# A change to a kernel

A Trainium2 kernel in Tile. Each change is traced through the code before it is run; then its result is given, and at the end why.

## The inputs

From the reference program:

~~~python
D_MODEL = 2048
BATCH = 1
SEQ = 1024
DEPTH = 1
GMLP_CHUNK = 128
GMLP_GROUPS = 4
GMLP_GROUP_DIM = 128
GMLP_WIDTH = GMLP_GROUPS * GMLP_GROUP_DIM
DN_HEADS = 8
DN_HEAD_DIM = 128
DN_WIDTH = DN_HEADS * DN_HEAD_DIM
DN_CONV = 4
DN_CHUNK = 64
XA_HEADS = 4
XA_HEAD_DIM = 128
XA_WIDTH = XA_HEADS * XA_HEAD_DIM
N_MEM = 256
MIX_WIDTH = GMLP_WIDTH + DN_WIDTH + XA_WIDTH
EPS = 1e-6
SEG_WIDTHS = (GMLP_WIDTH, GMLP_WIDTH, GMLP_WIDTH,
              DN_WIDTH, DN_WIDTH, DN_WIDTH, DN_WIDTH, DN_HEADS, DN_HEADS,
              XA_WIDTH, XA_WIDTH)
IN_WIDTH = sum(SEG_WIDTHS)
SPLIT_POINTS = tuple(sum(SEG_WIDTHS[:i + 1]) for i in range(len(SEG_WIDTHS) - 1))
kernel_name = "hybrid_gmlp_gated_deltanet_memxattn_block"
_drawn_inputs = setup_inputs
def setup_inputs(seed: int = 0) -> dict:
    key = jax.random.key(seed)
    ks = jax.random.split(key, 16)
    f32 = jnp.float32
    nrm = lambda k_, shp: jax.random.normal(k_, shp, f32)
    x = nrm(ks[0], (BATCH, SEQ, D_MODEL))
    mem = nrm(ks[1], (BATCH, N_MEM, D_MODEL))
    ln_g = 1.0 + 0.1 * nrm(ks[2], (DEPTH, D_MODEL))
    w_in = nrm(ks[3], (DEPTH, D_MODEL, IN_WIDTH)) * D_MODEL ** -0.5
    gmlp_ln_g = 1.0 + 0.1 * nrm(ks[4], (DEPTH, GMLP_WIDTH))
    gmlp_ln_b = 0.1 * nrm(ks[5], (DEPTH, GMLP_WIDTH))
    gmlp_ws = nrm(ks[6], (DEPTH, GMLP_GROUPS, GMLP_CHUNK, GMLP_CHUNK)) * GMLP_CHUNK ** -0.5
    gmlp_bs = 1.0 + 0.1 * nrm(ks[7], (DEPTH, GMLP_GROUPS, GMLP_CHUNK))
    conv_w = nrm(ks[8], (DEPTH, DN_CONV, 3 * DN_WIDTH)) * DN_CONV ** -0.5
    dn_a_log = jnp.log(jax.random.uniform(ks[9], (DEPTH, DN_HEADS), f32, minval=1.0, maxval=16.0))
    dt = jnp.exp(jax.random.uniform(ks[10], (DEPTH, DN_HEADS), f32,
                                    minval=math.log(1e-3), maxval=math.log(1e-1)))
    dn_dt_bias = dt + jnp.log(-jnp.expm1(-dt))
    dn_norm_g = 1.0 + 0.1 * nrm(ks[11], (DEPTH, DN_HEAD_DIM))
    mem_norm_g = 1.0 + 0.1 * nrm(ks[12], (DEPTH, D_MODEL))
    w_mem_kv = nrm(ks[13], (DEPTH, D_MODEL, 2 * XA_WIDTH)) * D_MODEL ** -0.5
    w_out = nrm(ks[14], (DEPTH, MIX_WIDTH, D_MODEL)) * MIX_WIDTH ** -0.5
    final_g = 1.0 + 0.1 * nrm(ks[15], (D_MODEL,))
    return {"x": x, "mem": mem, "ln_g": ln_g, "w_in": w_in,
            "gmlp_ln_g": gmlp_ln_g, "gmlp_ln_b": gmlp_ln_b, "gmlp_ws": gmlp_ws, "gmlp_bs": gmlp_bs,
            "conv_w": conv_w, "dn_a_log": dn_a_log, "dn_dt_bias": dn_dt_bias, "dn_norm_g": dn_norm_g,
            "mem_norm_g": mem_norm_g, "w_mem_kv": w_mem_kv, "w_out": w_out, "final_g": final_g}
def setup_inputs(seed=0):
    import zlib
    import numpy as np
    out = dict(_drawn_inputs(seed))
    spreads = {}
    factors = {'gmlp_ln_g': 4.471,
     'gmlp_ln_b': 4.129,
     'gmlp_bs': 3.209,
     'mem_norm_g': 8.0,
     'dn_norm_g': 3.029}
    for name, (base, spread) in spreads.items():
        noise = np.random.default_rng([zlib.crc32(name.encode()), seed]).standard_normal(out[name].shape)
        drawn = base * np.exp(spread * noise) if base else spread * noise
        out[name] = __import__('jax').numpy.asarray(drawn.astype(out[name].dtype))
    for name, factor in factors.items():
        out[name] = (out[name] * factor).astype(out[name].dtype)
    return out
~~~

## The kernel

This version passes the check below. Parts that the changes do not touch are left out, as marked.

~~~python
import heapq
import math
from contextlib import ExitStack, contextmanager
import concourse.bass as bass
import concourse.tile as tile
from concourse import mybir
from concourse._compat import with_exitstack
F32 = mybir.dt.float32
F32R = mybir.dt.float32r
AF = mybir.ActivationFunctionType
ALU = mybir.AluOpType
AX = mybir.AxisListType
PSUM = bass.MemoryType.PSUM
DRAM = bass.MemoryType.DRAM
P = 128
D = 2048
KT = D // P
NQ = 4
SEQ = 1024
HT = 512
NT = HT // P
NMEM = 256
GW, DW, XW = 512, 1024, 512
NG, NH, NX = 4, 8, 4
EPS = 1e-6
C_U, C_V, C_Z = 0, GW, 2 * GW
C_Q = 3 * GW
C_K = C_Q + DW
C_DV = C_K + DW
C_DZ = C_DV + DW
C_AB = C_DZ + DW
C_CQ = C_AB + 2 * NH
C_CZ = C_CQ + XW
KP = 4
NEG = -1.0e30
GELU_C = math.sqrt(2.0 / math.pi)
GELU_A = 0.044715
# ... lines 38 to 40 left out
class Engine:
    def __init__(self, plan, eng, ns):
        self.plan, self.eng, self.ns = plan, eng, ns
    def __getattr__(self, name):
        fn = getattr(self.ns, name)
        return lambda *a, **k: self.plan.add(self.eng, name, fn, a, k)
class Plan:
    SEEN = {"pe": 55.0, "act": 35.0, "dve": 35.0, "pool": 78.0, "sp": 60.0}
    SLACK = 600.0
    OVERLAP = {"pe": 0.0, "act": 90.0, "dve": 80.0, "pool": 50.0, "sp": 0.0}
    DMA_RATE = 300.0
    DMA_FIXED = 1600.0
    SWITCH = 300.0
    def __init__(self, nc):
        self.ops = []
        self.seen = {}
        self.heir = {}
        self.users = {}
        self.cls = 5.0
        self.gate = None
        self.bundle = None
        self.pe = Engine(self, "pe", nc.tensor)
        self.act = Engine(self, "act", nc.scalar)
        self.dve = Engine(self, "dve", nc.vector)
        self.pool = Engine(self, "pool", nc.gpsimd)
        self.sp = Engine(self, "sp", nc.sync)
    @contextmanager
    def rank(self, cls):
        old, self.cls = self.cls, cls
        yield
        self.cls = old
    @contextmanager
    def behind(self, op):
        old, self.gate = self.gate, op
        yield
        self.gate = old
    @contextmanager
    def together(self):
        self.bundle = []
        yield
        self.bundle = None
    def region(self, ap):
        name = ap.tensor.name
        step = list(ap.ap)
        if ap.space == PSUM:
            return name, 0, P, 1
        if ap.space == DRAM:
            return name, 0, 1, 1
        p0 = ap.offset // step[0][0]
        lo = ap.offset % step[0][0]
        at = {0}
        for s, n in step[1:-1]:
            at = {b + s * i for b in at for i in range(n)}
        s, n = step[-1]
        mask = 0
        for b in at:
            b0, b1 = (lo + b) >> 5, (lo + b + s * (n - 1)) >> 5
            mask |= ((1 << (b1 - b0 + 1)) - 1) << b0
        return name, p0, p0 + step[0][1], mask
    def add(self, eng, name, fn, args, kw):
        o = Op()
        o.eng, o.fn, o.args, o.kw, o.cls, o.idx = eng, fn, args, kw, self.cls, len(self.ops)
        o.succ, o.n, o.ready = [], 0, 0.0
        outs, ins = [], []
        for i, a in enumerate(args):
            if hasattr(a, "tensor"):
                (outs if i == 0 else ins).append(a)
        for key, a in kw.items():
            if hasattr(a, "tensor"):
                (outs if key in ("out", "accum_out") else ins).append(a)
        self.price(o, name, outs, ins)
        deps = set()
        if self.gate is not None:
            deps.add(self.gate)
        for write, aps in ((False, ins), (True, outs)):
            for ap in aps:
                key, p0, p1, mask = self.region(ap)
                log = self.seen.setdefault(key, [])
                keep = []
                for e in log:
                    q0, q1, m, w, op = e
                    if p0 < q1 and q0 < p1 and mask & m:
                        if (write or w) and op is not o:
                            deps.add(op)
                        if write and p0 <= q0 and q1 <= p1 and not m & ~mask:
                            continue
                    keep.append(e)
                keep.append((p0, p1, mask, write, o))
                self.seen[key] = keep
                if key in self.users:
                    self.users[key].append(o)
                    if write:
                        deps.update(self.users.get(self.heir[key], ()))
        o.lead, o.tail = o, []
        if eng == "pe" and self.bundle is not None:
            if self.bundle:
                o.lead = self.bundle[0]
                o.lead.tail.append(o)
            self.bundle.append(o)
        for d in deps:
            if d.lead is not o.lead and o.lead not in d.succ:
                d.succ.append(o.lead)
                o.lead.n += 1
        self.ops.append(o)
        return o
    def price(self, o, name, outs, ins):
# ... lines 147 to 181 left out
    def issue(self):
        free = dict.fromkeys(self.SEEN, 0.0)
        soon = {e: [] for e in free}
        now = {e: [] for e in free}
        held = {"dve": 0.0, "pool": 0.0}
        dma = 0.0
        for o in self.ops:
            if o.n == 0 and o.lead is o:
                heapq.heappush(soon[o.eng], (0.0, o.idx))
        left = len(self.ops)
        while left:
            best = None
            for e in free:
                if now[e]:
                    t = free[e]
                elif soon[e]:
                    t = max(free[e], soon[e][0][0])
                else:
                    continue
                if best is None or t < best[0]:
                    best = (t, e)
            t, e = best
            while soon[e] and soon[e][0][0] <= t:
                i = heapq.heappop(soon[e])[1]
                heapq.heappush(now[e], (self.ops[i].cls, i))
            head = self.ops[heapq.heappop(now[e])[1]]
            for o in (head, *head.tail):
                t = max(t, free[e])
                o.at = t
                left -= 1
                if o.lock:
                    t = max(t, held["pool" if e == "dve" else "dve"])
                end = t + o.cost
                if o.lock:
                    held[e] = end
                free[e] = end - min(self.OVERLAP[e], 0.5 * o.cost)
                done = end + o.lat
                if o.nbytes:
                    dma = max(dma, end) + o.nbytes / self.DMA_RATE
                    done = dma + self.DMA_FIXED + o.lat
                for s in o.succ:
                    if s.eng != e or o.nbytes:
                        when = done + self.SEEN[s.eng] + (self.SLACK if s.eng == "pe" else 0.0)
                    elif e == "pe":
                        when = free[e]
                    else:
                        when = end + 34.0
                    s.ready = max(s.ready, when)
                    s.n -= 1
                    if s.n == 0:
                        heapq.heappush(soon[s.eng], (s.ready, s.idx))
            if head.tail:
                free[e] += self.SWITCH
        self.ops.sort(key=lambda o: (o.at, o.idx))
        for o in self.ops:
            o.fn(*o.args, **o.kw)
@with_exitstack
def kernel_body(
# ... lines 240 to 254 left out
    w_mem_kv: bass.AP,
    w_out: bass.AP,
    final_g: bass.AP,
    out: bass.AP,
):
    nc = tc.nc
    x, mem, w_in, out = x[0], mem[0], w_in[0], out[0]
    w_mem_kv, w_out, conv_w = w_mem_kv[0], w_out[0], conv_w[0]
    sb = ctx.enter_context(tc.tile_pool(name="sb", bufs=1))
    ps = ctx.enter_context(tc.tile_pool(name="ps", bufs=1, space=PSUM))
    dr = ctx.enter_context(tc.tile_pool(name="dr", bufs=1, space=DRAM))
    R = Plan(nc)
    V, S, G, PE, Q = R.dve, R.act, R.pool, R.pe, R.sp
    rank, behind = R.rank, R.behind
    def C(shape, name, dt=F32):
        return sb.tile(list(shape), dt, name=name, tag=name)[:]
    def DT(shape, name):
        return dr.tile(list(shape), F32, name=name, tag=name)[:]
    class Ring:
        def __init__(self, tag, n, shape, pool=sb, dt=F32):
            self.bufs = [pool.tile(list(shape), dt, name=f"{tag}{i}", tag=f"{tag}{i}")[:] for i in range(n)]
            self.i = 0
        def __call__(self):
            self.i += 1
            return self.bufs[(self.i - 1) % len(self.bufs)]
    class Slots:
        def __init__(self, tag, n, shape):
            self.tag, self.n, self.shape, self.names = tag, n, list(shape), []
        def __call__(self, dt=F32):
            i = len(self.names)
            t = sb.tile(self.shape, dt, name=f"{self.tag}_{i}", tag=self.tag, bufs=self.n)[:]
            self.names.append(t.tensor.name)
            R.users[t.tensor.name] = []
            R.heir[t.tensor.name] = self.names[i - self.n] if i >= self.n else None
            return t
    def bc(ap, n):
        return ap.unsqueeze(ap.ndim).to_broadcast(list(ap.shape) + [n])
    def rep(ap, n):
        return ap.unsqueeze(1).to_broadcast([ap.shape[0], n, ap.shape[1]])
    def tok(ap):
        return ap.rearrange("p (t c) -> p t c", c=P)
    ahq = [C([P, NT, 4, P], f"ahi{q}", F32R) for q in range(NQ)]
    alq = [C([P, NT, 4, P], f"alo{q}", F32R) for q in range(NQ)]
    ahi = [ahq[k // 4][:, :, k % 4] for k in range(KT)]
    alo = [alq[k // 4][:, :, k % 4] for k in range(KT)]
    wraw = Ring("wraw", 2, [P, 2 * HT])
    whi = Ring("whi", 2, [P, 2 * HT], dt=F32R)
    wlo = Ring("wlo", 2, [P, 2 * HT], dt=F32R)
    kvraw = [*wraw.bufs]
    kvhi, kvlo = [*whi.bufs], [*wlo.bufs]
    for r in (wraw, whi, wlo):
        r.bufs = [b[:, i * HT : (i + 1) * HT] for b in r.bufs for i in range(2)]
    whi.bufs.append(C([P, HT], "whi4", F32R))
    wlo.bufs.append(C([P, HT], "wlo4", F32R))
    ring = {t: Slots(t, 4, [P, HT]) for t in ("kT", "qT", "vs", "kd", "ai")}
    ring |= {t: Slots(t, 2, [P, 2 * HT]) for t in ("inv", "gt")}
    ring["ut"] = Ring("ut", 2, [P, 2 * HT])
    ring["zg"] = Ring("zg", 4, [P, HT])
    ring["E"] = Ring("E", 2, [P, HT])
    ring["tn"] = Ring("tn", 4, [P, HT])
    ring["xr"] = Ring("xr", 2, [P, HT + 3])
    ring["hs"] = Ring("hs", 4, [P, 10, NT])
    jk = C([P, HT], "jk")
    small = Ring("small", 8, [P, 8])
    acc = [ps.tile([P, HT], F32, name=f"acc{i}", tag=f"acc{i}")[:] for i in range(4)]
    dnr = Ring("dn", 4, [P, HT], pool=ps)
    turn = {"acc": 0, "tp": 0, "dn": 0}
    def main_bank():
        turn["acc"] += 1
        return acc[turn["acc"] % 2]
    def tpb():
        turn["tp"] += 1
        return acc[2 + turn["tp"] % 2]
    ident, ones, utri, mneg = (C([P, P], n) for n in ("ident", "ones", "utri", "mneg"))
    G.memset(ident, 0.0)
    G.affine_select(out=ident, in_=ident, compare_op=ALU.not_equal, fill=1.0, base=0,
                    pattern=[[-1, P]], channel_multiplier=1)
    G.memset(ones, 1.0)
    mhalf = C([P, 8], "mhalf")
    G.memset(mhalf, -0.5)
    def rsqrt_to(o, a):
        with rank(1):
            G.tensor_tensor(out=o, in0=a, in1=mhalf[:, : a.shape[1]], op=ALU.pow)
    def split_to(hi, lo, src, eng):
        S.copy(hi, src)
        eng.tensor_tensor(out=lo, in0=src, in1=hi, op=ALU.subtract)
    def raw_piece(src, cls=4):
        raw = wraw()
        v = raw if src.ndim == 2 else raw.rearrange("p (k c) -> p k c", k=src.shape[1])
        with rank(cls):
            Q.dma_start(v, src)
        return raw
    def split_piece(raw, eng):
        hi, lo = whi(), wlo()
        with rank(2):
            split_to(hi, lo, raw, eng)
        return hi, lo
    def w_piece(src, eng=None):
        return split_piece(raw_piece(src), eng or V)
    marks = []
    def mm(a, lhs, rhs, start, stop):
        with rank(9):
            return PE.matmul(a, lhs, rhs, start=start, stop=stop)
    def triple(a, l, r, start, stop):
        mm(a, l[0], r[0], start, False)
        mm(a, l[0], r[1], False, False)
        return mm(a, l[1], r[0], False, stop)
# ... lines 362 to 376 left out
    def ahl(k):
        return ahi[k], alo[k]
    def row_scale(xq):
        s = small()
        for c in range(4):
            S.activation(jk, xq[c], AF.Square, accum_out=s[:, c : c + 1])
        V.tensor_reduce(s[:, 4:5], s[:, 0:4], axis=AX.X, op=ALU.add)
        V.tensor_scalar(s[:, 4:5], s[:, 4:5], 1.0 / D, EPS, op0=ALU.mult, op1=ALU.add)
        rsqrt_to(s[:, 5:6], s[:, 4:5])
        return s[:, 5:6]
    def row_tiles(tag):
        if tag in ("inv", "gt", "ut"):
            return [b[:, i * HT : (i + 1) * HT] for b in (ring[tag](), ring[tag]()) for i in range(2)]
        return [ring[tag]() for _ in range(4)]
    gb = [ring["zg"]() for _ in range(4)]
    kvraw += [ring["ut"]() for _ in range(2)]
    mem_rows = [row_tiles("kT"), row_tiles("qT")]
    x_rows = {}
    def load_mem(q):
        for mt in range(2):
            Q.dma_start(mem_rows[mt][q], mem[mt * P : (mt + 1) * P, q * HT : (q + 1) * HT])
    def load_kv(k):
        Q.dma_start(kvraw[k % 4], w_mem_kv[k * P : (k + 1) * P])
    def load_x(tt, tag, after=(None,) * 4):
        x_rows[tt] = row_tiles(tag)
        for c in range(4):
            with behind(after[c] or R.gate):
                Q.dma_start(x_rows[tt][c], x[tt * P : (tt + 1) * P, c * HT : (c + 1) * HT])
# ... lines 405 to 419 left out
    def spare():
        turn["dn"] = 1 - turn["dn"]
        return flip[turn["dn"]]
# ... lines 423 to 427 left out
    def spread_mem(q):
        h, l = (ring[t](F32R).rearrange("p (k n) -> p k n", k=4) for t in ("gt", "inv"))
        for mt in range(2):
            tp = spare()
            for k in range(4):
                PE.transpose(tp[:, k * P : (k + 1) * P], mem_rows[mt][q][:, k * P : (k + 1) * P], ident)
            sl = slice(mt * P, (mt + 1) * P)
            with rank(2):
                split_to(h[:, :, sl], l[:, :, sl], tok(tp), V)
        return h, l
    def spread_gain(c, pt):
        PE.matmul(pt, ones[0:1], gb[c][0:1], start=True, stop=True)
        with rank(3):
            S.copy(gb[c], pt)
    def prep(tt, put, bank):
        xq = x_rows[tt]
        r = row_scale(xq)
        for q in range(NQ):
            V.scalar_tensor_tensor(xq[q], xq[q], r, gb[q], op0=ALU.mult, op1=ALU.mult)
            tp = bank()
            for k in range(4):
                PE.transpose(tp[:, k * P : (k + 1) * P], xq[q][:, k * P : (k + 1) * P], ident)
            put(q, tok(tp))
    def put0(tt):
        def put(q, tp):
            split_to(ahq[q][:, tt], alq[q][:, tt], tp, V)
        return put
# ... lines 455 to 465 left out
        hi, lo = kvhi[k % 2], kvlo[k % 2]
# ... lines 467 to 510 left out
        S.activation(t[0], va[mt], AF.Copy, scale=rm[mt])
        V.scalar_tensor_tensor(t[1], va[mt], rm[mt], t[0], op0=ALU.mult, op1=ALU.subtract)
# ... lines 513 to 522 left out
    R.gate = kvmark[-1]
    G.affine_select(out=utri, in_=ones, compare_op=ALU.is_ge, fill=0.0, base=0,
                    pattern=[[1, P]], channel_multiplier=-1)
    G.memset(mneg, 0.0)
    G.affine_select(out=mneg, in_=mneg, compare_op=ALU.is_ge, fill=NEG, base=0,
                    pattern=[[1, P]], channel_multiplier=-1)
# ... lines 529 to 548 left out
    V.tensor_scalar(col2[:, 8:9], pt[:, 8:9], 0.5, None, op0=ALU.mult)
    abf = ring["E"]()[:, 0 : KT * 16].rearrange("p (k c) -> p k c", c=16)
    Q.dma_start(abf, w_in[:, C_AB : C_AB + 16].rearrange("(k p) c -> p k c", p=P))
    abw = C([P, KT * 32 + 96], "abw", F32R)
    V.tensor_scalar(abw[:, KT * 32 :], ident[:, 0:96], 0.0, None, op0=ALU.mult)
    abv = abw[:, 0 : KT * 32].rearrange("p (k c) -> p k c", c=32)
    S.copy(abv[:, :, 0:16], abf)
    V.tensor_tensor(out=abv[:, :, 16:32], in0=abf, in1=abv[:, :, 0:16], op=ALU.subtract)
    halo = C([P, 24, 3], "halo")
    G.memset(halo, 0.0)
    st = [C([P, P], f"st{h}") for h in range(NH)]
    for h in range(NH):
        G.memset(st[h], 0.0)
    tblk = C([P, 2 * NT, 64], "tblk")
    G.memset(tblk[0:64], 0.0)
    for u in ring["ut"].bufs:
        G.memset(u, 0.0)
    wsT = [C([P, P], f"wsT{g}") for g in range(NG)]
    bt = [C([P, P], f"bt{g}") for g in range(NG)]
    bsb = ring["E"]()
    Q.dma_start(bsb[0:1], gmlp_bs[0:1].rearrange("o g t -> o (g t)"))
    tp = dnr()
    PE.matmul(tp, ones[0:1], bsb[0:1], start=True, stop=True)
    V.tensor_scalar(bsb, tp, 0.25, None, op0=ALU.mult)
    wt = tok(ring["E"]())
    Q.dma_start(wt, gmlp_ws[0].rearrange("g t s -> t g s"))
    tp = dnr()
    for g in range(NG):
        PE.transpose(tp[:, g * P : (g + 1) * P], wt[:, g], ident)
    for g in range(NG):
        V.tensor_tensor(out=wsT[g], in0=tp[:, g * P : (g + 1) * P], in1=utri, op=ALU.mult)
    tp = dnr()
    for g in range(NG):
        sl = slice(g * P, (g + 1) * P)
        PE.matmul(tp[:, sl], ones, wsT[g], start=True, stop=True)
        V.scalar_tensor_tensor(bt[g], tp[:, sl], col2[:, 4 + g : 5 + g], bsb[:, sl], op0=ALU.mult, op1=ALU.add)
    R.gate = None
    mix_d = [[DT([P, HT], f"mixd{h}_{k}") for k in range(KT)] for h in range(2)]
    hT_d = DT([KT, P, HT], "hTd")
    wide = [acc[2], acc[3], acc[0], acc[1]]
    def put1(tt):
        def put(q, tp):
            t = ring["tn"]()
            S.copy(t, tp.rearrange("p t c -> p (t c)"))
            Q.dma_start(hT_d[4 * q : 4 * q + 4, :, tt * P : (tt + 1) * P].rearrange("k p n -> p k n"), tok(t))
        return put
    def refill(src, k, eng, raw=None):
        if raw is None:
            raw = wraw()
        Q.dma_start(raw, src[k])
        split_to(ahi[k], alo[k], tok(raw), eng)
    def wide_banks():
        i = turn["acc"] % 2
        return [acc[2], acc[3], acc[1 - i], acc[i]]
    def half(hf):
        def project(c0):
            return proj(w_in, c0, ahl)
        def store_mix(k, t):
            Q.dma_start(mix_d[hf][k], t)
        def tanh_gate(a, o):
            t = ring["tn"]()
            with rank(1):
                S.activation(t, a, AF.Tanh, scale=0.5)
                V.scalar_tensor_tensor(o, t, 1.0, a, op0=ALU.add, op1=ALU.mult)
        def to_tokens(src):
            tp = tpb()
            for tt in range(NT):
                PE.transpose(tp[:, tt * P : (tt + 1) * P], src[:, tt * P : (tt + 1) * P], ident)
            return tok(tp)
        def gelu2(a, o):
            t = ring["tn"]()
            with rank(1):
                S.copy(o, a)
                S.activation(t, a, AF.Square)
            V.scalar_tensor_tensor(t, t, 1.0 / GELU_A, o, op0=ALU.add, op1=ALU.mult)
            S.activation(t, t, AF.Tanh, scale=GELU_A * GELU_C)
            V.scalar_tensor_tensor(o, t, 1.0, o, op0=ALU.add, op1=ALU.mult)
        vk = [ring[tag]() for tag in ("ai", "ai", "kd", "kd")]
        aa = wide_banks()
        for k in range(KT):
            if hf == 1:
                refill(hT_d, k, V)
            w = w_piece(w_in[k * P : (k + 1) * P, C_V : C_V + GW])
            for tt in (2, 3, 0, 1) if k == KT - 1 else range(NT):
                triple(aa[tt], (ahi[k][:, tt], alo[k][:, tt]), w, k == 0, k == KT - 1)
        for tt in (2, 3, 0, 1):
            gelu2(aa[tt], vk[tt])
        for tt in range(NT):
            s = small()
            V.bn_stats(s[:, 0:6], vk[tt])
            m = small()
            V.bn_aggr(m[:, 0:2], s[:, 0:6])
            V.tensor_scalar(m[:, 1:2], m[:, 1:2], 4.0 * EPS, None, op0=ALU.add)
            rsqrt_to(m[:, 2:3], m[:, 1:2])
            V.tensor_scalar(vk[tt], vk[tt], m[:, 0:1], m[:, 2:3], op0=ALU.subtract, op1=ALU.mult)
        for g in range(NG):
            u = ring["qT"]()
            gelu2(project(C_U + g * P), u)
            if hf == 0:
                with behind(marks[-4]):
                    load_x(NT + g, ("inv", "gt")[g % 2])
                    prep(NT + g, put1(g), tpb)
            z = ring["kT"]()
            tanh_gate(project(C_Z + g * P), z)
            V.tensor_tensor(out=z, in0=z, in1=u, op=ALU.mult)
            d = tpb()
            for tt in range(NT):
                PE.matmul(d[:, tt * P : (tt + 1) * P], vk[tt][:, g * P : (g + 1) * P], wsT[g],
                          start=True, stop=True)
            V.scalar_tensor_tensor(tok(u), tok(d), col2[:, g : g + 1], rep(bt[g], NT), op0=ALU.mult, op1=ALU.add)
            V.tensor_tensor(out=u, in0=u, in1=z, op=ALU.mult)
            store_mix(g, u)
        sm = 1.0 / math.sqrt(P)
        mkT, mv = [], []
        for i in range(NX // 2):
            for j, (tag, to) in enumerate((("gt", mkT), ("inv", mv))):
                t = ring[tag](F32R).rearrange("p (h s m) -> p h s m", h=2, s=2)
                G.dma_start(t, kv_d[j, 2 * i : 2 * i + 2].rearrange("h p s m -> p h s m"))
                to += [t[:, 0], t[:, 1]]
        for h in range(NX):
            cq = [ring["kT"](F32R) for _ in range(2)]
            with rank(1):
                split_to(*cq, project(C_CQ + h * P), V)
            pT = [[ring[tag](F32R) for tag in ("vs", "kd")] for _ in range(2)]
            for t2 in range(2):
                d = tpb()
# ... lines 675 to 696 left out
                for m in range(2):
                    sl = slice(t2 * 2 * P, (t2 + 1) * 2 * P)
                    split_to(pT[m][0][:, sl], pT[m][1][:, sl], tp[:, 2 * m * P : (2 * m + 2) * P], V)
            z = ring["qT"]()
            tanh_gate(project(C_CZ + h * P), z)
            d = tpb()
            for m in range(2):
                sl = slice(m * P, (m + 1) * P)
                PE.matmul(d, mv[h][:, 0, sl], pT[m][0], start=m == 0, stop=False)
                PE.matmul(d, mv[h][:, 0, sl], pT[m][1], start=False, stop=False)
                PE.matmul(d, mv[h][:, 1, sl], pT[m][0], start=False, stop=m == 1)
            V.scalar_tensor_tensor(z, d, 0.5, z, op0=ALU.mult, op1=ALU.mult)
            store_mix(NG + NH + h, z)
        NU = NT * NH
        a = main_bank()
        for k in range(KT):
            wk = abw[:, k * 32 : k * 32 + P]
            mm(a, wk, ahi[k], k == 0, False)
            mm(a, wk, alo[k], False, k == KT - 1)
        ab = ring["tn"]()[0:32]
        with rank(1):
            S.copy(ab, a[0:32])
        sc = C([P, 12, NT, NH], f"sc{hf}") if hf == 0 else scs[0]
        scs.append(sc)
        beta, gg, gc, egl, edk, ngb = (sc[:, i] for i in range(6))
        w0, w1, w2, w3, w4, egc = (sc[:, i] for i in range(6, 12))
        gc_d = DT([NT, NH, P], f"gcd{hf}")
        tp = tpb()
        for tt in range(NT):
# ... lines 726 to 763 left out
        def conv(which, h, o):
# ... lines 765 to 778 left out
            V.scalar_tensor_tensor(o, t, 1.0, o, op0=ALU.add, op1=ALU.mult)
        def sumsq(o, src):
            for tt in range(NT):
                S.activation(jk[:, 0:P], src[:, tt], AF.Square, accum_out=o[:, tt : tt + 1])
        def qk(h, q, k, hs, gt):
            qt = to_tokens(q)
            sumsq(hs[:, 0], qt)
# ... lines 786 to 823 left out
            return kd, ai
        def inverse(gt, n, cls):
            gd = ring["inv"]()[0:32].rearrange("p (a b) -> p a b", b=32)
            gv = gt.rearrange("p h t i -> p (h t) i")
# ... lines 828 to 851 left out
        def levels(gt, tdr, udr):
            NB = 2 * NT
# ... lines 854 to 895 left out
            return ut
        def scan_step(i, h, tt, q, k, kd, hs, ai, u, vs):
            s = st[h]
            sl = slice(tt * P, (tt + 1) * P)
            d0, d1 = dnr.bufs[2 * i], dnr.bufs[2 * i + 1]
            with rank(1):
                PE.matmul(d0[:, 0:P], k[:, sl], s, start=True, stop=True)
                V.scalar_tensor_tensor(r3[i], d0[:, 0:P], ngb[:, tt, h : h + 1], vs[:, tt],
                                       op0=ALU.mult, op1=ALU.add)
                PE.matmul(d1[:, 0:P], u[:, tt], r3[i], start=True, stop=True)
                S.activation(ww[i], d1[:, 0:P], AF.Copy, scale=hs[:, 3, tt : tt + 1])
                PE.matmul(d0[:, 0:P], q[:, sl], s, start=True, stop=False)
                PE.matmul(d1[:, 0:P], kd[:, tt], ww[i], start=True, stop=True)
                V.scalar_tensor_tensor(s, s, egl[:, tt, h : h + 1], d1[:, 0:P], op0=ALU.mult, op1=ALU.add)
                PE.matmul(d0[:, 0:P], ai[:, tt], ww[i], start=False, stop=True)
                S.copy(vs[:, tt], d0[:, 0:P])
        def heads_out(h, hs, ob, z):
            sumsq(hs[:, 5], ob)
            V.reciprocal(hs[:, 6], hs[:, 0])
            V.tensor_scalar(hs[:, 6], hs[:, 6], 1.0 / P, None, op0=ALU.mult)
            V.tensor_tensor(out=hs[:, 7], in0=hs[:, 6], in1=hs[:, 5], op=ALU.mult)
            V.tensor_scalar(hs[:, 7], hs[:, 7], 1.0 / P, EPS, op0=ALU.mult, op1=ALU.add)
            V.tensor_scalar(hs[:, 8], hs[:, 0], float(P), None, op0=ALU.mult)
            V.tensor_tensor(out=hs[:, 8], in0=hs[:, 7], in1=hs[:, 8], op=ALU.mult)
            rsqrt_to(hs[:, 9], hs[:, 8])
            V.tensor_tensor(out=ob, in0=ob, in1=bc(hs[:, 9], P), op=ALU.mult)
            tp = dnr()
            for tt in range(NT):
                PE.transpose(tp[:, tt * P : (tt + 1) * P], ob[:, tt], ident)
            V.scalar_tensor_tensor(z, tp, col2[:, 8:9], z, op0=ALU.mult, op1=ALU.mult)
            store_mix(NG + h, z)
        for p in range(NH // 2):
            hp = (2 * p, 2 * p + 1)
            gt = ring["gt"]().rearrange("p (h t i) -> p h t i", h=2, i=P)
            qs, ks, hss, rest, vss, zs = [], [], [], [], [], []
            for i, h in enumerate(hp):
                q = ring["qT"]()
                conv(0, h, q)
                k = ring["kT"]()
                conv(1, h, k)
                hs = ring["hs"]()
                qs.append(q)
                ks.append(k)
                hss.append(hs)
                rest.append(qk(h, q, k, hs, gt[:, i]))
            inv = inverse(gt, f"{hf}{p}", 8 if p < NH // 2 - 1 else 5)
            for i, h in enumerate(hp):
                v = ring["tn"]()
                conv(2, h, v)
                vs = tok(ring["vs"]())
                V.tensor_tensor(out=vs, in0=to_tokens(v), in1=bc(hss[i][:, 4], P), op=ALU.mult)
                vss.append(vs)
            for i, h in enumerate(hp):
                z = ring["zg"]()
                tanh_gate(project(C_DZ + h * P), z)
                zs.append(z)
            ut = levels(gt, *inv)
            for tt in range(NT):
                for i, h in enumerate(hp):
                    kd, ai = rest[i]
                    scan_step(i, h, tt, qs[i], ks[i], kd, hss[i], ai, ut[:, i], vss[i])
            for i, h in enumerate(hp):
                heads_out(h, hss[i], vss[i], zs[i])
    scs = []
    small4 = [C([P, NT, 2 * NH], "abt")]
    gr = C([NT * NH, P], "gr")
    y1 = C([P, 2 * NT, 32], "y1")
    y2 = C([P, 2 * NT, 64], "y2")
    r3 = [C([P, P], f"r3_{i}") for i in range(2)]
    ww = [C([P, P], f"ww_{i}") for i in range(2)]
    half(0)
    half(1)
    fg = [ring["ai"]() for _ in range(4)]
    for c in range(4):
        Q.dma_start(fg[c], final_g[c * HT : (c + 1) * HT].partition_broadcast(P))
    order = list(range(NG)) + list(range(NG + NH, KT)) + list(range(NG, NG + NH))
    for hf in range(2):
        ys = [[None] * 4 for _ in range(NT)]
        ssy = [small() for _ in range(NT)]
        def finish(tt):
            r = ssy[tt]
            V.scalar_tensor_tensor(r[:, 4:5], r[:, 3:4], 1.0 / D, r[:, 4:5], op0=ALU.mult, op1=ALU.add)
            rsqrt_to(r[:, 5:6], r[:, 4:5])
            r0 = hf * HT + tt * P
            for c in (3, 0, 1, 2):
                y = ys[tt][c]
                to = Q
                if c == 3:
                    V.scalar_tensor_tensor(y, y, r[:, 5:6], fg[c], op0=ALU.mult, op1=ALU.mult)
                elif c < 2:
                    S.activation(y, y, AF.Copy, scale=r[:, 5:6])
                    if hf == 1 and tt >= 2:
                        to = S
                else:
                    V.tensor_scalar(y, y, r[:, 5:6], None, op0=ALU.mult)
                to.dma_start(out[r0 : r0 + P, c * HT : (c + 1) * HT], y)
        for c in range(4):
            cs = slice(c * HT, (c + 1) * HT)
            last = hf == 1 and c == 3
            aa = [dnr() for _ in range(NT)] if 4 * hf + c in (3, 5, 7) else wide_banks()
            def close(tt):
                y = ring[(("kT", "qT"), ("vs", "kd"))[c % 2][tt // 2]]()
                xr = ring["E"]()
                r0 = hf * HT + tt * P
                Q.dma_start(xr, x[r0 : r0 + P, cs])
                with rank(1):
                    V.tensor_tensor(out=y, in0=aa[tt], in1=xr, op=ALU.add)
                S.activation(jk, y, AF.Square, accum_out=ssy[tt][:, c : c + 1])
                if c < 3:
                    G.tensor_tensor(out=y, in0=y, in1=fg[c], op=ALU.mult)
                ys[tt][c] = y
                if c == 2:
                    r = ssy[tt]
                    V.tensor_reduce(r[:, 4:5], r[:, 0:3], axis=AX.X, op=ALU.add)
                    V.tensor_scalar(r[:, 4:5], r[:, 4:5], 1.0 / D, EPS, op0=ALU.mult, op1=ALU.add)
                if c == 3:
                    finish(tt)
            def product(tt, k, i, w):
                sl = slice(tt * P, (tt + 1) * P)
                triple(aa[tt], (ahi[k][:, tt], alo[k][:, tt]), w, i == 0, i == KT - 1)
            held = []
            for i, k in enumerate(order):
                if c == 0:
                    refill(mix_d[hf], k, V, ring["zg"]() if hf else None)
                w = w_piece(w_out[k * P : (k + 1) * P, cs], (G, V)[i % 2] if c else G)
                if last and i >= KT - 4:
                    held.append((k, i, w))
                else:
                    for tt in range(NT):
                        product(tt, k, i, w)
            for tt in range(NT):
                for h in held:
                    product(tt, *h)
                close(tt)
    with tc.manual_schedule():
        R.issue()
_INS = ['x', 'mem', 'ln_g', 'w_in', 'gmlp_ln_g', 'gmlp_ln_b', 'gmlp_ws', 'gmlp_bs', 'conv_w', 'dn_a_log',
        'dn_dt_bias', 'dn_norm_g', 'mem_norm_g', 'w_mem_kv', 'w_out', 'final_g']
_OUTS = [((1, 1024, 2048), 'float32')]
def kernel(**inputs):
    import numpy as _np
    import concourse.bacc as _bacc
    import concourse.tile as _tile
    from concourse import mybir as _mybir
    from concourse.bass_utils import run_bass_kernel_spmd as _run
    nc = _bacc.Bacc("TRN2", target_bir_lowering=False, num_devices=1)
    arrays, args = {}, []
    for name in _INS:
        a = _np.ascontiguousarray(inputs[name])
        arrays[f"in_{name}_dram"] = a
        args.append(nc.dram_tensor(f"in_{name}_dram", a.shape, _mybir.dt.from_np(a.dtype), kind="ExternalInput").ap())
    for i, (shape, dtype) in enumerate(_OUTS):
        dt = _mybir.dt.from_np(_np.dtype(dtype))
        args.append(nc.dram_tensor(f"out_{i}_dram", shape, dt, kind="ExternalOutput").ap())
# ... lines 1050 to 1055 left out
~~~

## The check

Each version is built for the chip and then run in the instruction-level simulator with its race detector on. The run must end, and the outputs must be finite and agree with the reference within bounds. A version can fail by a data race, a semaphore race, a deadlock, NaN or inf, wrong values, a read of memory that it has not written, or a refusal by the build. The simulator fills memory that was never written with NaN and refuses most reads of bytes that still belong to an earlier tile. Tile gives a tile its slot at its first write; tiles of one tag take their slots in the order in which the code first writes them, while other ready work may be reordered; a deadlock over slots is found when the kernel is built.

## Change 1, to the kernel above

~~~diff
--- before.py
+++ after.py
@@ -56,6 +56,7 @@
         self.seen = {}
         self.heir = {}
         self.users = {}
+        self.pieces = set()
         self.cls = 5.0
         self.gate = None
         self.bundle = None
@@ -85,7 +86,7 @@
         if ap.space == PSUM:
             return name, 0, P, 1
         if ap.space == DRAM:
-            return name, 0, 1, 1
+            return name + (f" {ap.offset}" if name in self.pieces else ""), 0, 1, 1
         p0 = ap.offset // step[0][0]
         lo = ap.offset % step[0][0]
         at = {0}
@@ -130,7 +131,7 @@
                 if key in self.users:
                     self.users[key].append(o)
                     if write:
-                        deps.update(self.users.get(self.heir[key], ()))
+                        deps.update(self.users.get(self.heir.get(key), ()))
         o.lead, o.tail = o, []
         if eng == "pe" and self.bundle is not None:
             if self.bundle:
@@ -266,6 +267,7 @@
     R = Plan(nc)
     V, S, G, PE, Q = R.dve, R.act, R.pool, R.pe, R.sp
     rank, behind = R.rank, R.behind
+    R.pieces.add(out.tensor.name)
     def C(shape, name, dt=F32):
         return sb.tile(list(shape), dt, name=name, tag=name)[:]
     def DT(shape, name):
@@ -287,6 +289,11 @@
             R.users[t.tensor.name] = []
             R.heir[t.tensor.name] = self.names[i - self.n] if i >= self.n else None
             return t
+    def heir(old, name, tag):
+        t = sb.tile([P, 4 * HT], F32, name=name, tag=tag)[:]
+        R.users[t.tensor.name] = []
+        R.heir[t.tensor.name] = old.tensor.name
+        return t
     def bc(ap, n):
         return ap.unsqueeze(ap.ndim).to_broadcast(list(ap.shape) + [n])
     def rep(ap, n):
@@ -295,6 +302,8 @@
         return ap.rearrange("p (t c) -> p t c", c=P)
     ahq = [C([P, NT, 4, P], f"ahi{q}", F32R) for q in range(NQ)]
     alq = [C([P, NT, 4, P], f"alo{q}", F32R) for q in range(NQ)]
+    for t in (*ahq, *alq):
+        R.users[t.tensor.name] = []
     ahi = [ahq[k // 4][:, :, k % 4] for k in range(KT)]
     alo = [alq[k // 4][:, :, k % 4] for k in range(KT)]
     wraw = Ring("wraw", 2, [P, 2 * HT])
@@ -561,8 +570,6 @@
         G.memset(st[h], 0.0)
     tblk = C([P, 2 * NT, 64], "tblk")
     G.memset(tblk[0:64], 0.0)
-    for u in ring["ut"].bufs:
-        G.memset(u, 0.0)
     wsT = [C([P, P], f"wsT{g}") for g in range(NG)]
     bt = [C([P, P], f"bt{g}") for g in range(NG)]
     bsb = ring["E"]()
@@ -585,16 +592,52 @@
     R.gate = None
     mix_d = [[DT([P, HT], f"mixd{h}_{k}") for k in range(KT)] for h in range(2)]
     hT_d = DT([KT, P, HT], "hTd")
-    wide = [acc[2], acc[3], acc[0], acc[1]]
+    set1 = list(range(NG)) + list(range(NG + NH, KT))
+    set2 = list(range(NG, NG + NH))
+    t_d = [[[DT([P, 2 * HT], f"td{c}_{j}_{i}") for i in range(2)] for j in range(NH)] for c in range(2)]
+    s13_d = [DT([P, 2 * HT], f"s13d{j}") for j in range(NH)]
+    s2_d = [DT([P, HT], f"s2d{j}") for j in range(NH)]
+    s4_d = [DT([P, HT], f"s4d{j}") for j in range(NH)]
+    left, right = slice(0, HT), slice(HT, 2 * HT)
+    def weight_sums(c, j):
+        u, v = ring["ut"](), ring["ut"]()
+        cs = slice(2 * c * HT, (2 * c + 2) * HT)
+        with rank(6):
+            Q.dma_start(u, w_out[set1[j] * P : (set1[j] + 1) * P, cs])
+            Q.dma_start(v, w_out[set2[j] * P : (set2[j] + 1) * P, cs])
+            G.tensor_tensor(out=u[:, left], in0=u[:, right], in1=u[:, left], op=ALU.subtract)
+            G.tensor_tensor(out=u[:, right], in0=v[:, right], in1=u[:, right], op=ALU.subtract)
+            G.tensor_tensor(out=v[:, right], in0=v[:, right], in1=u[:, left], op=ALU.subtract)
+            G.tensor_tensor(out=v[:, left], in0=v[:, left], in1=v[:, right], op=ALU.subtract)
+            Q.dma_start(t_d[c][j][0], u)
+            Q.dma_start(t_d[c][j][1], v)
+    def mix_sums(j, u):
+        if set1[j] not in (2, 3):
+            a, b, c = (ring["tn"]() for _ in range(3))
+        else:
+            ab, cd = ring["inv"](), ring["inv"]()
+            a, b, c, d = ab[:, left], ab[:, right], cd[:, left], cd[:, right]
+        with rank(6):
+            Q.dma_start(a, mix_d[0][set1[j]])
+            Q.dma_start(b, mix_d[0][set2[j]])
+            G.tensor_tensor(out=b, in0=a, in1=b, op=ALU.add)
+            G.tensor_tensor(out=c, in0=b, in1=u, op=ALU.subtract)
+            G.tensor_tensor(out=a, in0=u, in1=a, op=ALU.subtract)
+            Q.dma_start(s13_d[j][:, right], b)
+            Q.dma_start(s2_d[j], c)
+            Q.dma_start(s13_d[j][:, left], a)
+            if set1[j] in (2, 3):
+                Q.dma_start(d, mix_d[1][set2[j]])
+                G.tensor_tensor(out=d, in0=d, in1=c, op=ALU.subtract)
+                Q.dma_start(s4_d[j], d)
     def put1(tt):
         def put(q, tp):
             t = ring["tn"]()
             S.copy(t, tp.rearrange("p t c -> p (t c)"))
             Q.dma_start(hT_d[4 * q : 4 * q + 4, :, tt * P : (tt + 1) * P].rearrange("k p n -> p k n"), tok(t))
         return put
-    def refill(src, k, eng, raw=None):
-        if raw is None:
-            raw = wraw()
+    def refill(src, k, eng):
+        raw = wraw()
         Q.dma_start(raw, src[k])
         split_to(ahi[k], alo[k], tok(raw), eng)
     def wide_banks():
@@ -629,6 +672,8 @@
             if hf == 1:
                 refill(hT_d, k, V)
             w = w_piece(w_in[k * P : (k + 1) * P, C_V : C_V + GW])
+            if hf == 0 and k % 4 == 3:
+                weight_sums(0, k // 4)
             for tt in (2, 3, 0, 1) if k == KT - 1 else range(NT):
                 triple(aa[tt], (ahi[k][:, tt], alo[k][:, tt]), w, k == 0, k == KT - 1)
         for tt in (2, 3, 0, 1):
@@ -641,7 +686,14 @@
             V.tensor_scalar(m[:, 1:2], m[:, 1:2], 4.0 * EPS, None, op0=ALU.add)
             rsqrt_to(m[:, 2:3], m[:, 1:2])
             V.tensor_scalar(vk[tt], vk[tt], m[:, 0:1], m[:, 2:3], op0=ALU.subtract, op1=ALU.mult)
-        for g in range(NG):
+        late = []
+        if hf == 1:
+            for g in range(NG // 2, NG):
+                v_d = DT([P, NT, P], f"vd{g}")
+                for tt in range(NT):
+                    Q.dma_start(v_d[:, tt], vk[tt][:, g * P : (g + 1) * P])
+                late.append(v_d)
+        def gmlp(g):
             u = ring["qT"]()
             gelu2(project(C_U + g * P), u)
             if hf == 0:
@@ -651,13 +703,25 @@
             z = ring["kT"]()
             tanh_gate(project(C_Z + g * P), z)
             V.tensor_tensor(out=z, in0=z, in1=u, op=ALU.mult)
+            if hf == 1 and g >= NG // 2:
+                vg = tok(ring["E"]())
+                Q.dma_start(vg, late[g - NG // 2])
+                vg = [vg[:, tt] for tt in range(NT)]
+            else:
+                vg = [vk[tt][:, g * P : (g + 1) * P] for tt in range(NT)]
             d = tpb()
             for tt in range(NT):
-                PE.matmul(d[:, tt * P : (tt + 1) * P], vk[tt][:, g * P : (g + 1) * P], wsT[g],
-                          start=True, stop=True)
+                PE.matmul(d[:, tt * P : (tt + 1) * P], vg[tt], wsT[g], start=True, stop=True)
             V.scalar_tensor_tensor(tok(u), tok(d), col2[:, g : g + 1], rep(bt[g], NT), op0=ALU.mult, op1=ALU.add)
             V.tensor_tensor(out=u, in0=u, in1=z, op=ALU.mult)
             store_mix(g, u)
+            if hf == 0:
+                for i in range(2):
+                    weight_sums((2 * g + i + 4) // 8, (2 * g + i + 4) % 8)
+            else:
+                mix_sums(g, u)
+        for g in range(NG if hf == 0 else NG // 2):
+            gmlp(g)
         sm = 1.0 / math.sqrt(P)
         mkT, mv = [], []
         for i in range(NX // 2):
@@ -707,6 +771,12 @@
                 PE.matmul(d, mv[h][:, 1, sl], pT[m][0], start=False, stop=m == 1)
             V.scalar_tensor_tensor(z, d, 0.5, z, op0=ALU.mult, op1=ALU.mult)
             store_mix(NG + NH + h, z)
+            if hf == 0:
+                weight_sums(1, 4 + h)
+            else:
+                mix_sums(NG + h, z)
+        for u in ring["ut"].bufs:
+            G.memset(u, 0.0)
         NU = NT * NH
         a = main_bank()
         for k in range(KT):
@@ -924,6 +994,11 @@
                 PE.transpose(tp[:, tt * P : (tt + 1) * P], ob[:, tt], ident)
             V.scalar_tensor_tensor(z, tp, col2[:, 8:9], z, op0=ALU.mult, op1=ALU.mult)
             store_mix(NG + h, z)
+            if hf == 1 and h not in (2, 3):
+                t = ob.rearrange("p t c -> p (t c)")
+                Q.dma_start(t, s2_d[h])
+                G.tensor_tensor(out=t, in0=z, in1=t, op=ALU.subtract)
+                Q.dma_start(s4_d[h], t)
         for p in range(NH // 2):
             hp = (2 * p, 2 * p + 1)
             gt = ring["gt"]().rearrange("p (h t i) -> p h t i", h=2, i=P)
@@ -956,6 +1031,9 @@
                     scan_step(i, h, tt, qs[i], ks[i], kd, hss[i], ai, ut[:, i], vss[i])
             for i, h in enumerate(hp):
                 heads_out(h, hss[i], vss[i], zs[i])
+        if hf == 1:
+            for g in range(NG // 2, NG):
+                gmlp(g)
     scs = []
     small4 = [C([P, NT, 2 * NH], "abt")]
     gr = C([NT * NH, P], "gr")
@@ -965,68 +1043,135 @@
     ww = [C([P, P], f"ww_{i}") for i in range(2)]
     half(0)
     half(1)
-    fg = [ring["ai"]() for _ in range(4)]
+    fg = [ring["zg"]() for _ in range(4)]
     for c in range(4):
         Q.dma_start(fg[c], final_g[c * HT : (c + 1) * HT].partition_broadcast(P))
-    order = list(range(NG)) + list(range(NG + NH, KT)) + list(range(NG, NG + NH))
-    for hf in range(2):
-        ys = [[None] * 4 for _ in range(NT)]
-        ssy = [small() for _ in range(NT)]
-        def finish(tt):
-            r = ssy[tt]
-            V.scalar_tensor_tensor(r[:, 4:5], r[:, 3:4], 1.0 / D, r[:, 4:5], op0=ALU.mult, op1=ALU.add)
-            rsqrt_to(r[:, 5:6], r[:, 4:5])
-            r0 = hf * HT + tt * P
-            for c in (3, 0, 1, 2):
-                y = ys[tt][c]
-                to = Q
-                if c == 3:
-                    V.scalar_tensor_tensor(y, y, r[:, 5:6], fg[c], op0=ALU.mult, op1=ALU.mult)
-                elif c < 2:
-                    S.activation(y, y, AF.Copy, scale=r[:, 5:6])
-                    if hf == 1 and tt >= 2:
-                        to = S
+    araw = Ring("", 0, None)
+    old = ring["gt"]()
+    araw.bufs = [ring["ai"](), ring["ai"](), old[:, left], old[:, right]]
+    ah8, al8 = Ring("", 0, None), Ring("", 0, None)
+    for r, ts in ((ah8, ahq[0:2]), (al8, alq[0:2])):
+        r.bufs = [t.rearrange("p t k c -> p (t k c)")[:, i * HT : (i + 1) * HT] for t in ts for i in range(4)]
+    xin = Ring("", 0, None)
+    xin.bufs = ring["E"].bufs + ring["tn"].bufs
+    ssy = [[small() for _ in range(NT)] for _ in range(2)]
+    ys = [[[None] * 4 for _ in range(NT)] for _ in range(2)]
+    def form(src):
+        raw = araw()
+        Q.dma_start(raw, src)
+        hi, lo = ah8(), al8()
+        with rank(2):
+            split_to(hi, lo, raw, V)
+        return hi, lo
+    def close(half_, t):
+        r, r0 = ssy[half_][t], half_ * HT + t * P
+        if half_ == 0:
+            V.tensor_reduce(r[:, 4:5], r[:, 0:4], axis=AX.X, op=ALU.add)
+            V.tensor_scalar(r[:, 4:5], r[:, 4:5], 1.0 / D, EPS, op0=ALU.mult, op1=ALU.add)
+        else:
+            V.scalar_tensor_tensor(r[:, 4:5], r[:, 2:3], 1.0 / D, r[:, 4:5], op0=ALU.mult, op1=ALU.add)
+        rsqrt_to(r[:, 5:6], r[:, 4:5])
+        for c in (2, 0, 1, 3):
+            y = ys[half_][t][c]
+            to = Q
+            if half_ == 0 or c == 2:
+                V.scalar_tensor_tensor(y, y, r[:, 5:6], fg[c], op0=ALU.mult, op1=ALU.mult)
+            elif c == 3:
+                V.tensor_scalar(y, y, r[:, 5:6], None, op0=ALU.mult)
+            else:
+                S.activation(y, y, AF.Copy, scale=r[:, 5:6])
+                if t >= 2:
+                    to = S
+            to.dma_start(out[r0 : r0 + P, c * HT : (c + 1) * HT], y)
+    order = [j for j in range(NH) if set1[j] not in (2, 3)] + [set1.index(2), set1.index(3)]
+    def wo(i, c):
+        return w_out[i * P : (i + 1) * P, c * HT : (c + 1) * HT]
+    def add(o, a, b):
+        with rank(1):
+            V.tensor_tensor(out=o, in0=a, in1=b, op=ALU.add)
+    def add_x(half_, t, c, a=None):
+        y, r0 = ys[half_][t][c], half_ * HT + t * P
+        xt = xin()
+        Q.dma_start(xt, x[r0 : r0 + P, c * HT : (c + 1) * HT])
+        add(y, y if a is None else a, xt)
+    def square(half_, t, c):
+        S.activation(jk, ys[half_][t][c], AF.Square, accum_out=ssy[half_][t][:, c : c + 1])
+    banks = [wide_banks(), [dnr() for _ in range(NT)]]
+    for cp in range(2):
+        c1, c2 = 2 * cp, 2 * cp + 1
+        if cp == 0:
+            slots = []
+            for i, (o, tag) in enumerate(((ahq[2], "ahi2"), (ahq[3], "ahi3"), (alq[2], "alo2"), (alq[3], "alo3"))):
+                t = heir(o, f"y{i}", tag)
+                slots += [t[:, k * HT : (k + 1) * HT] for k in range(4)]
+        else:
+            slots = [ring[tag]() for tag in ("kT", "qT", "vs", "kd") for _ in range(4)]
+        y = {k: slots[4 * i : 4 * i + 4] for i, k in enumerate(("11", "12", "22", "21"))}
+        for t in range(NT):
+            ys[1][t][c1], ys[1][t][c2], ys[0][t][c2], ys[0][t][c1] = (y[k][t] for k in ("11", "12", "22", "21"))
+        def take1(t, a):
+            add_x(1, t, c1, a)
+            with rank(1):
+                S.copy(y["12"][t], a)
+        def take6(t, a):
+            add(y["12"][t], a, y["12"][t])
+        def take7(t, a):
+            add(y["22"][t], a, y["12"][t])
+            add_x(1, t, c2)
+        def take4(t, a):
+            add(y["21"][t], a, y["22"][t])
+            add_x(0, t, c2)
+            add_x(0, t, c1)
+            square(0, t, c1)
+        def take5(t, a):
+            add(y["22"][t], a, y["22"][t])
+            add(y["12"][t], a, y["12"][t])
+            square(0, t, c2)
+            if cp == 1:
+                close(0, t)
+        def take3(t, a):
+            add(y["12"][t], a, y["12"][t])
+            square(1, t, c2)
+            G.tensor_tensor(out=y["12"][t], in0=y["12"][t], in1=fg[c2], op=ALU.mult)
+            if cp == 1:
+                r = ssy[1][t]
+                V.tensor_tensor(out=r[:, 0:1], in0=r[:, 0:1], in1=r[:, 1:2], op=ALU.add)
+                V.tensor_tensor(out=r[:, 0:1], in0=r[:, 0:1], in1=r[:, 3:4], op=ALU.add)
+                V.tensor_scalar(r[:, 4:5], r[:, 0:1], 1.0 / D, EPS, op0=ALU.mult, op1=ALU.add)
+        def take2(t, a):
+            add(y["11"][t], a, y["11"][t])
+            square(1, t, c1)
+            if cp == 0:
+                G.tensor_tensor(out=y["11"][t], in0=y["11"][t], in1=fg[c1], op=ALU.mult)
+            else:
+                close(1, t)
+        products = (
+            (take1, lambda j: mix_d[1][set1[j]], lambda j: wo(set1[j], c1)),
+            (take6, lambda j: s2_d[j], lambda j: t_d[cp][j][1][:, right]),
+            (take7, lambda j: s13_d[j][:, left], lambda j: t_d[cp][j][0][:, right]),
+            (take4, lambda j: mix_d[0][set2[j]], lambda j: t_d[cp][j][1][:, left]),
+            (take5, lambda j: s13_d[j][:, right], lambda j: t_d[cp][j][0][:, left]),
+            (take3, lambda j: s4_d[j], lambda j: wo(set2[j], c2)),
+            (take2, lambda j: mix_d[1][set2[j]], lambda j: wo(set2[j], c1)),
+        )
+        for n, (take, left_of, right_of) in enumerate(products):
+            bank = banks[0] if cp == 0 and n < 5 else banks[(n + cp) % 2]
+            last = cp == 1 and n == 6
+            def product(t, i, a, w):
+                sl = slice(t * P, (t + 1) * P)
+                triple(bank[t], (a[0][:, sl], a[1][:, sl]), w, i == 0, i == NH - 1)
+            held = []
+            for i, j in enumerate(order):
+                a, w = form(left_of(j)), w_piece(right_of(j))
+                if last and i >= NH - 4:
+                    held.append((i, a, w))
                 else:
-                    V.tensor_scalar(y, y, r[:, 5:6], None, op0=ALU.mult)
-                to.dma_start(out[r0 : r0 + P, c * HT : (c + 1) * HT], y)
-        for c in range(4):
-            cs = slice(c * HT, (c + 1) * HT)
-            last = hf == 1 and c == 3
-            aa = [dnr() for _ in range(NT)] if 4 * hf + c in (3, 5, 7) else wide_banks()
-            def close(tt):
-                y = ring[(("kT", "qT"), ("vs", "kd"))[c % 2][tt // 2]]()
-                xr = ring["E"]()
-                r0 = hf * HT + tt * P
-                Q.dma_start(xr, x[r0 : r0 + P, cs])
-                with rank(1):
-                    V.tensor_tensor(out=y, in0=aa[tt], in1=xr, op=ALU.add)
-                S.activation(jk, y, AF.Square, accum_out=ssy[tt][:, c : c + 1])
-                if c < 3:
-                    G.tensor_tensor(out=y, in0=y, in1=fg[c], op=ALU.mult)
-                ys[tt][c] = y
-                if c == 2:
-                    r = ssy[tt]
-                    V.tensor_reduce(r[:, 4:5], r[:, 0:3], axis=AX.X, op=ALU.add)
-                    V.tensor_scalar(r[:, 4:5], r[:, 4:5], 1.0 / D, EPS, op0=ALU.mult, op1=ALU.add)
-                if c == 3:
-                    finish(tt)
-            def product(tt, k, i, w):
-                sl = slice(tt * P, (tt + 1) * P)
-                triple(aa[tt], (ahi[k][:, tt], alo[k][:, tt]), w, i == 0, i == KT - 1)
-            held = []
-            for i, k in enumerate(order):
-                if c == 0:
-                    refill(mix_d[hf], k, V, ring["zg"]() if hf else None)
-                w = w_piece(w_out[k * P : (k + 1) * P, cs], (G, V)[i % 2] if c else G)
-                if last and i >= KT - 4:
-                    held.append((k, i, w))
-                else:
-                    for tt in range(NT):
-                        product(tt, k, i, w)
-            for tt in range(NT):
+                    for t in range(NT):
+                        product(t, i, a, w)
+            for t in range(NT):
                 for h in held:
-                    product(tt, *h)
-                close(tt)
+                    product(t, *h)
+                take(t, bank[t])
     with tc.manual_schedule():
         R.issue()
 _INS = ['x', 'mem', 'ln_g', 'w_in', 'gmlp_ln_g', 'gmlp_ln_b', 'gmlp_ws', 'gmlp_bs', 'conv_w', 'dn_a_log',
~~~

### Trace

**1. The hunks in order.**
- `Plan.pieces`: DRAM keys of `out` gain the AP's offset. `heir.get` replaces indexing.
- `heir()`: makes a [P, 2048] F32 tile under an existing tag, with `R.heir` naming the old tile. The eight `ahq`/`alq` tiles get `users` lists.
- The zeroing of `ut` moves from the prelude into `half`, after the attention loop.
- New DRAM tiles: `td*`, `s13d*`, `s2d*`, `s4d*`, `vd2`, `vd3`. New `weight_sums`, `mix_sums`.
- `refill` loses its `raw` argument.
- `half`: the `for g` body becomes `gmlp(g)`. In half 1, g = 2, 3 run after the heads from `v_d`. `heads_out` forms `s4_d` for h not in (2, 3).
- Tail: a seven-product scheme over two column pairs. It uses rings `araw`, `ah8`, `al8`, `xin`, all eight PSUM banks, `fg` in `zg`, and y slots in ahi2/ahi3/alo2/alo3, then kT/qT/vs/kd.

**2. `out` by offset.** Could two writes overlap unordered? Each store covers rows `r0 : r0 + P` and columns `c * HT`. The 8 row blocks times 4 column blocks give 32 distinct offsets and disjoint areas, and nothing reads `out`. Only needless ordering disappears.

**3. `heir.get(key)`.** `ahq` keys are in `users` but not in `heir`. The lookup gives None, then `users.get(None, ())` gives `()`, so no KeyError arises.

**4. Weight sums.** With B11, B12 in `u` and B21, B22 in `v`:
- `u[left]` = B12 − B11 = T1.
- `u[right]` = B22 − B12 = T3.
- `v[right]` = B22 − T1 = T2.
- `v[left]` = B21 − T2 = −T4.

The third line reads `v[right]` before replacing it, as needed. Coverage of (c, j):
- k = 3, 7, 11, 15 give (0, 0..3).
- g = 0, 1 give (0, 4..7).
- g = 2, 3 give (1, 0..3), since (8..11)//8 = 1.
- Attention h gives (1, 4..7).

All 16 are written before the tail.

**5. `ut` and its zeros.** Do `levels` blocks that rely on zero still find zero? The last `weight_sums` of half 0 is recorded before `for u in ring["ut"].bufs: G.memset(u, 0.0)`, and the write rule of `add` makes the memset depend on those DMAs' reads. `levels` comes later in both halves. Its body is partly left out, but zeroing again in half 1, before its `levels`, gives it the same starting state as half 0. Earlier users (`kvraw`) are fixed tiles, ordered by `seen`.

**6. Mix sums.** `set1` = 0,1,2,3,12..15 and `set2` = 4..11. A11, A12 are half 1; A21, A22 are half 0.
- `b` = A21 + A22 = S1.
- `c` = S1 − A11 = S2.
- `a` = A11 − A21 = S3.
- S4 = A12 − S2.

For j = 0, 1 and 4..7, `heads_out` reads `s2_d[h]`. It was written by `gmlp(0)`, `gmlp(1)` or by `mix_sums(NG + h, z)`, all recorded earlier. For j = 2, 3, `mix_d[1][6]` and `mix_d[1][7]` come from heads 2 and 3, before the late `gmlp`. In `heads_out`, the DMA into `ob` follows the transposes' reads through `seen`. So every `s4_d[j]` is written exactly once.

**7. Deferred `gmlp`.** `v_d[:, tt]` receives `vk[tt][:, g * P : (g + 1) * P]` after the normalisation, and `vg[:, tt]` reads it back with shape [128, 128]. `vk` slots in `ai`/`kd` pass on only after all recorded users, these DMAs included. `ahi`/`alo` still hold half 1, because `form` is recorded after `half(1)`. The operands stay F32 against `wsT`.

**8. `inv` in the late `mix_sums`.** Two slots are taken per call. Each first write depends on all users of the tile two before, and those belong to the last inverse or to j = 2. Every such edge points backwards in recording order, so it forms no cycle. Pool reads only SBUF here, as it must.

**9. The heir tiles.** The old tiles hold 4·4·128 = 2048 words, and the new ones 4·512 = 2048 words: 8 KiB each, same tag, one slot. Can a y write precede a last matmul read of ahi2? The first write takes `self.users.get(self.heir.get(key), ())`, and those lists were registered before the first instruction. All uses ended with `gmlp(3)`. `ah8`/`al8` use only `ahq[0:2]` and `alq[0:2]`, so no old name is read afterwards.

**10. Name collision.** The heirs are named y0..y3, while `C([P, 2 * NT, 32], "y1")` and `"y2"` already exist. If `tensor.name` is made unique, nothing happens. If it is equal, the key shares its log with the old tile: both tiles' entries only add edges backwards, and the old y1/y2 had no `users` list to lose. Tags differ, so slots differ. Whether the builder refuses an equal explicit name is not printed; default names repeat in loops, which points against refusal. A small residue remains.

**11. The seven products.**
- take1: y11 = P1 + x, y12 = P1.
- take6: y12 += P6.
- take7: y22 = P7 + y12, then y12 += x.
- take4: `a` is −P4, so y21 = y22 − P4. Only then does y22 gain x, and then y21.
- take5: y22 and y12 += P5.
- take3: y12 += P3.
- take2: y11 += P2.

Thus C12 = P1+P6+P5+P3, C21 = P1+P6+P7−P4, C22 = P1+P6+P7+P5, C11 = P1+P2. x enters each once. The right operands match: T2 at `[1]` right, T3 at `[0]` right, −T4 at `[1]` left, T1 at `[0]` left.

**12. PSUM.** In take1 VectorE and ScalarE both read bank `a`, and the plan records no edge between two reads. The Trainium skill's PSUM page says even read against read in one bank and quadrant collides. Tile orders any same-bank pair of two engines within a tensor, and `manual_schedule` fixes only the order of emission, so the pair is serialised. Each VectorE add has at most one PSUM input. Bank choice: cp 0 uses 0,0,0,0,0,1,0; cp 1 uses 1,0,1,0,1,0,1. Reuse waits through `seen` on the takes. Each group starts at `i == 0` and stops at `i == 7`, one group per bank at 512 fp32 columns.

**13. Rings in the tail.** `araw` has four buffers, `ah8`/`al8` eight, `whi`/`wlo` five. The last product holds four pairs (i = 4..7), which fits both. `small` has 8 buffers, exactly the 8 of `ssy`, with no later call. `xin` has 6 fixed tiles of [P, 512]. `fg` fills the four `zg` tiles after their last head reads.

**14. Normalisation.** Half 0 reduces columns 0..3 after both squares of cp 1, and all four columns use `fg`. Half 1 sums 0, 1, 3 in take3 and adds column 2 in `close`. Columns 0, 1, 3 were multiplied by `fg` on Pool after their squares; column 2 gets it in `close`. Each gain is applied once.

**15. Precision.** The sums are fp32 and each is split into hi and lo with three products, dropping only lo·lo. The new cancellation costs a few fp32-level roundings against rows of comparable size. That is small for a usual bound, though the bound is not printed.

**16. Weighing.** No fault was found. The riskiest new access is the first write into ahi2/ahi3/alo2/alo3 under the y tiles, closed by the `users` registration and `deps.update(self.users.get(self.heir.get(key), ()))`. What remains is the repeated names y1/y2 and the left-out parts. The forecast is a pass.

Verdict before the run: it passes the check (chance of passing: 84 in 100).

### Result

The version passed the check.

## Why change 1 passed

A near version produced NaN or inf:

~~~text
NonfiniteError: s2d2_264 has 65536 nan elements, 100%
~~~

From that version to this one:

~~~diff
--- before.py
+++ after.py
@@ -616,6 +616,6 @@
             a, b, c = (ring["tn"]() for _ in range(3))
         else:
-            ab, c = ring["inv"](), ring["inv"]()[:, left]
-            a, b = ab[:, left], ab[:, right]
+            ab, cd = ring["inv"](), ring["inv"]()
+            a, b, c, d = ab[:, left], ab[:, right], cd[:, left], cd[:, right]
         with rank(6):
             Q.dma_start(a, mix_d[0][set1[j]])
@@ -627,4 +627,8 @@
             Q.dma_start(s2_d[j], c)
             Q.dma_start(s13_d[j][:, left], a)
+            if set1[j] in (2, 3):
+                Q.dma_start(d, mix_d[1][set2[j]])
+                G.tensor_tensor(out=d, in0=d, in1=c, op=ALU.subtract)
+                Q.dma_start(s4_d[j], d)
     def put1(tt):
         def put(q, tp):
@@ -991,5 +995,5 @@
             V.scalar_tensor_tensor(z, tp, col2[:, 8:9], z, op0=ALU.mult, op1=ALU.mult)
             store_mix(NG + h, z)
-            if hf == 1:
+            if hf == 1 and h not in (2, 3):
                 t = ob.rearrange("p t c -> p (t c)")
                 Q.dma_start(t, s2_d[h])
~~~

The place that the near version broke is the order of recording between `heads_out` and the deferred `gmlp(g)`. In half 1, `gmlp(2)` and `gmlp(3)` run after all heads, and only they call `mix_sums(2, u)` and `mix_sums(3, u)`, which write `s2_d[2]` and `s2_d[3]`.

The near version used `if hf == 1:` in `heads_out`, so heads 2 and 3 read `s2_d[2]` and `s2_d[3]` before those writes were recorded. `add` makes dependencies only on earlier recorded operations, so the late write waits for the read. The message matches: `s2d2_264` has 65536 NaN elements, 128 · 512, the whole tile.

This version reads there only under `h not in (2, 3)`. For j = 2 and 3 the fourth sum moves into `mix_sums`, with `c` still in SBUF: `Q.dma_start(d, mix_d[1][set2[j]])`, then `d - c` into `s4_d[j]`. `set2[2]` = 6 and `set2[3]` = 7 were stored by heads 2 and 3 through `store_mix(NG + h, z)`, recorded earlier. The second half of `cd` supplies `d`.

The rule that decides is in the code (recording order gives the edges) and in the check's NaN fill; the message names the tile.

The trace in hindsight. The forecast was right. Step 6 decided it: it named the producer of every `s2_d[h]` read in `heads_out` and saw that `mix_d[1][6]` and `mix_d[1][7]` precede the late `gmlp`. 

Step 8's "those belong to the last inverse or to j = 2" rests on `inverse`, partly left out. Step 5 rests on left-out `levels`. Step 10 guessed about equal names and step 12 about `manual_schedule`. The pass settles, for the checker, that y1 and y2 are accepted, that the two bank reads raise nothing, and that the cancellation of step 15 stays within bounds. A chip was not run.

To carry over. When part of a loop is deferred past another phase, list each DRAM tile its body writes and check that every reader in that phase, for each index, is still recorded after the write. Where it is not, the consumer can move with the producer, as `s4_d` did for j = 2 and 3.
